# A change to a kernel

A Trainium2 kernel in Tile. Each change is traced through the code before it is run; then its result is given, and at the end why.

## The inputs

From the reference program:

~~~python
D_MODEL = 1024
BATCH = 1
SEQ = 1024
DEPTH = 1
DEC_BATCH = 8
DEC_SEQ = 8
PAST_LEN = 8192
PAGE_SIZE = 128
SSD_EXPAND = 2
SSD_WIDTH = SSD_EXPAND * D_MODEL
SSD_HEAD_DIM = 64
SSD_HEADS = SSD_WIDTH // SSD_HEAD_DIM
SSD_GROUPS = 8
SSD_HEADS_PER_GROUP = SSD_HEADS // SSD_GROUPS
SSD_STATE = 128
SSD_CONV = 4
SSD_CHUNK = 128
SSD_CONV_DIM = SSD_WIDTH + 2 * SSD_GROUPS * SSD_STATE
S5_WIDTH = D_MODEL
S5_GROUP_SIZE = 16
S5_GROUPS = S5_WIDTH // S5_GROUP_SIZE
S5_STATE = 64
DT_MIN = 0.001
DT_MAX = 0.1
NORM_EPS = 1e-6
PROJ_SIZES = (SSD_WIDTH, SSD_CONV_DIM, SSD_HEADS, S5_WIDTH, S5_WIDTH, D_MODEL, D_MODEL)
PROJ_DIM = sum(PROJ_SIZES)
kernel_name = 'hybrid_ssd_s5_gated_decode_step'
_first_inputs = setup_inputs
_narrow_inputs = setup_inputs
~~~

The reference program's inputs, by name, type and shape:

~~~text
x_prompt: float32 [1, 1024, 1024]
x_sample: float32 [8, 8, 1024]
state_conv: float32 [1, 8, 3, 4096]
state_ssm: float32 [1, 8, 32, 64, 128]
state_s5_re: float32 [1, 8, 64, 64]
state_s5_im: float32 [1, 8, 64, 64]
norm_w: float32 [1, 1024]
w_in: float32 [1, 1024, 10272]
conv_w: float32 [1, 4, 4096]
conv_b: float32 [1, 4096]
dt_bias: float32 [1, 32]
A_log: float32 [1, 32]
D_ssd: float32 [1, 32]
ssd_norm_w: float32 [1, 2048]
w_down_ssd: float32 [1, 2048, 1024]
lam_re: float32 [1, 64, 64]
lam_im: float32 [1, 64, 64]
log_dt: float32 [1, 64]
B_re: float32 [1, 64, 64, 16]
B_im: float32 [1, 64, 64, 16]
C_re: float32 [1, 64, 16, 64]
C_im: float32 [1, 64, 16, 64]
D_s5: float32 [1, 1024]
w_glu: float32 [1, 1024, 1024]
b_glu: float32 [1, 1024]
w_down_s5: float32 [1, 1024, 1024]
w_out: float32 [1, 1024, 1024]
final_norm_w: float32 [1024]
~~~

## The kernel

This version passes the check below. Parts that the changes do not touch are left out, as marked.

~~~python
import math
from contextlib import ExitStack
from itertools import chain
import numpy as np
import concourse.bacc as bacc
import concourse.bass as bass
import concourse.tile as tile
from concourse import mybir
from concourse.bass_utils import run_bass_kernel_spmd
F32 = mybir.dt.float32
F32R = mybir.dt.float32r
I32 = mybir.dt.int32
AF = mybir.ActivationFunctionType
ALU = mybir.AluOpType
MUL, ADD, SUB, MAX, MIN = ALU.mult, ALU.add, ALU.subtract, ALU.max, ALU.min
P = 128
TOK = 1088
BLOCKS = ((0, 512), (512, 288), (800, 288))
HALF, QTR = 544, 272
RAW, SQ = 4, 5
RATE_S5 = 1.57
BEFORE = (0, 0, 0, 0, 0, 0, 1, 1, 1, 1, 1, 1, 1, 1, 1, 1, 1, 1)
BESIDE = (2, 1, 1, 1, 2, 1, 1, 2, 1, 1, 3, 1, 2, 1, 1, 0, 2, 1)
AFTER = (2, 1, 2, 2, 1, 2, 2, 1, 2, 2, 1, 2, 3, 0, 0)
WARM = 8
EPS = 1e-6
NOSYNC = mybir.DependencyInfo(mybir.DependencyClass.NoSync, mybir.DependencyReason.DATA)
NEG = -1e30
STORES = {2: ((0, 2), (2, 4), (4, 6), (6, 8)), 5: ((0, 1), (5, 6), (1, 3), (6, 7), (3, 5), (7, 8))}
W_GLU, W_DS5, W_DSSD, W_OUT = 80, 88, 96, 112
C_ID, C_TRI, C_NEG, C_STRI, C_SNEG, C_SBLK, C_EYE, C_ONE, C_R4, C_S3, C_S4 = 0, 128, 256, 384, 448, 512, 576, 592, 720, 724, 728
NCONST = 760
K_NW, K_CW, K_CB, K_SNW, K_BG, K_DS, K_D5, K_DTB, K_AL, K_FW = 0, 8, 136, 168, 184, 192, 208, 216, 248, 280
NPACK = 288
class Ordered:
    def __init__(self, tc, engine):
        self.tc, self.engine, self.last, self.filler = tc, engine, None, None
        self.every, self.count = 1, 0
    def __getattr__(self, name):
        f = getattr(self.engine, name)
        def call(*args, **kw):
            ins = f(*args, **kw).ins
            if self.last is not None:
                self.tc.add_manual_dep(ins, self.last.name, NOSYNC, reason="order")
            self.last = ins
            self.count += 1
            if self.filler and self.count % self.every == 0:
                filler, self.filler = self.filler, None
                next(filler, None)
                self.filler = filler
        return call
class Kernel:
    def __init__(self, ctx, tc, a):
        self.ctx, self.tc, self.a, self.nc = ctx, tc, a, tc.nc
        self.n = 0
        self.pe = Ordered(tc, tc.nc.tensor)
        self.sync0 = Ordered(tc, tc.nc.sync)
        self.side = []
        self.credit = 0.0
        self.sums = self.s0 = None
    def pool(self, name, side=None, **kw):
        p = self.tc.tile_pool(name=name, bufs=1, side=side, reuse_waits="tile", **kw)
        return p
    def name(self, s):
        self.n += 1
        return f"{s}_{self.n}"
    def t(self, pool, shape, tag, bufs=1, dt=F32):
        return pool.tile(shape, dt, tag=tag, bufs=bufs, name=self.name(tag))
    def mm(self, *args, **kw):
        self.pe.matmul(*args, **kw)
    def tr(self, *args):
        self.pe.transpose(*args)
    def psum(self, tag):
        bufs = {"d": 3, "t": 2, "y": 2, "s": 1}[tag]
        return self.pp.tile([P, 512], F32, tag=tag, bufs=bufs, name=self.name("ps" + tag))
# ... lines 76 to 78 left out
        V.tensor_scalar(y.bitcast(I32), v.bitcast(I32), 1, None, op0=ALU.logical_shift_right)
# ... lines 80 to 84 left out
        for _ in range(3):
# ... lines 86 to 91 left out
    def rsqrt(self, pool, v, shape, tag, V=None):
        for y in self.rsqrt_steps(pool, v, shape, tag, V or self.nc.vector):
            pass
        return y
    def weights(self, idx, sync=None, S=None, V=None, cut=0):
        nc = self.nc
        raw = self.t(self.wp, [P, 8, P], "raw", 2)
        hi = self.t(self.wp, [P, 8, P], "whi", 2, F32R)
        lo = self.t(self.wp, [P, 8, P], "wlo", 2, F32R)
        (sync or nc.sync).dma_start(raw, self.a["wt"][idx])
        if S is None:
            for part in (slice(0, cut), slice(cut, 8)) if cut else (slice(0, 8),):
                self.split([x[:, part] for x in (hi, lo, raw)], nc.scalar, nc.vector)
        return hi, lo, raw
    @staticmethod
    def split(w, S, V):
        hi, lo, raw = w
        S.copy(hi, raw)
        V.tensor_tensor(lo, raw, hi.bitcast(F32), op=SUB)
    def dense(self, idx, xh, xl, evac, blocks=BLOCKS, w=None, mid=None):
        wh, wl, _ = w or self.weights(idx)
        n = 8
        for bi, (b0, nb) in enumerate(blocks):
            ps = self.psum("d")
            for k in range(n):
                if mid and k == 4:
                    mid()
                for j, (l, m) in enumerate(((wh, xh), (wl, xh), (wh, xl))):
                    self.mm(ps[:, :nb], l[:, k], m[k][:, b0:b0 + nb],
                            start=k == 0 and j == 0, stop=k == n - 1 and j == 2)
            evac(bi, b0, nb, ps[:, :nb])
            yield nb * len(blocks) / TOK if len(blocks) > 1 else 1
    def drive(self, main, rate=0.0):
        for part in main:
            self.credit += next(rate, 1) if hasattr(rate, "__next__") else rate * (part or 1)
            while self.credit >= 1:
                self.credit -= 1
                self.stage()
    def stage(self):
        while self.side:
            try:
                next(self.side[0])
                return True
            except StopIteration:
                self.side.pop(0)
        return False
    def flush(self):
        while self.stage():
            pass
        self.credit = 0.0
    def cmul_steps(self, E, tmp, shape, ore, oim, ar, ai, br, bi, tag="cm"):
        for o, x, y, op in ((ore, br, bi, SUB), (oim, bi, br, ADD)):
            t1 = self.t(tmp, shape, tag + "1")
            t2 = self.t(tmp, shape, tag + "2")
            E.tensor_tensor(t1, ar, x, op=MUL)
            yield
            E.tensor_tensor(t2, ai, y, op=MUL)
            yield
            E.tensor_tensor(o, t1, t2, op=op)
            yield
    def cmul(self, *args, **kw):
        for _ in self.cmul_steps(*args, **kw):
            pass
    def setup(self):
# ... lines 156 to 158 left out
        self.sg = ctx.enter_context(self.pool("stage", side="left"))
        self.pp = ctx.enter_context(self.pool("psum", space=bass.MemoryType.PSUM))
        self.dp = ctx.enter_context(self.tc.tile_pool(name="dram", bufs=1, space=bass.MemoryType.DRAM))
        self.cn = self.t(self.cp, [P, NCONST], "cn")
# ... lines 163 to 169 left out
        for nm, sh in (("cs", [32, TOK]), ("yz", [16, P, TOK]), ("ssq", [8, TOK]), ("rs", [8, TOK]),
                       ("dt", [P, TOK]), ("sz5", [8, P, TOK]), ("ta", [8, P, TOK]), ("tb", [8, P, TOK]), ("mb", [8, P, TOK])):
            self.d[nm] = [self.dp.tile(sh[1:], F32, tag=f"{nm}{i}", name=f"d_{nm}{i}") for i in range(sh[0])] \
                if len(sh) == 3 else self.dp.tile(sh, F32, tag=nm, name=f"d_{nm}")
    def zt(self):
        return self.t(self.sg, [P, 512], "zt", 3)
    def norm_in(self, tiles, dst, V, params):
        nc, a, pk = self.nc, self.a, self.pk
        S, G = Ordered(self.tc, nc.scalar), Ordered(self.tc, nc.gpsimd)
        sync = self.sync0
        self.hh = [self.t(self.hp, [P, TOK], f"hh{k}", dt=F32R) for k in range(8)]
        self.hl = [self.t(self.hp, [P, TOK], f"hl{k}", dt=F32R) for k in range(8)]
        ws, bank, raw = {}, {}, {}
        W = HALF // 4
        nw = lambda k: pk[:, K_NW + k:K_NW + k + 1]
        sl = lambda h: slice(HALF * h, HALF * h + HALF)
        part = lambda h, b: slice(HALF * h + QTR * b, HALF * h + QTR * b + QTR)
        def weight(j, cuts=(0, 8)):
            ws[j] = [self.t(self.wp, [P, 8, P], tag, 2, dt) for tag, dt in (("whi", F32R), ("wlo", F32R), ("raw", F32))]
            for k in zip(cuts, cuts[1:]):
                sync.dma_start(ws[j][2][:, slice(*k)], a["wt"][tiles[j]][:, slice(*k)])
                yield
        def weight_split(j, k0, k1):
            wh, wl, wr = (x[:, k0:k1] for x in ws[j])
            S.copy(wh, wr)
            V.tensor_tensor(wl, wr, wh.bitcast(F32), op=SUB)
        def product(j, h, k):
            wh, wl, _ = ws[j]
            for b in range(2):
                if k == 0:
                    bank[j, h, b] = self.psum("tdyddtyd"[4 * h + 2 * (j % 2) + b])
                for i, (l, m) in enumerate(((wh, self.hh), (wl, self.hh), (wh, self.hl))):
                    self.mm(bank[j, h, b][:, :QTR], l[:, k], m[k][:, part(h, b)], start=k + i == 0, stop=k == 7 and i == 2)
        def pair(j, h, lag):
            for k in range(8 + lag):
                if k < 8:
                    product(j, h, k)
                if k >= lag:
                    product(j + 1, h, k - lag)
                for jj, kk in ((j, k), (j + 1, k - lag)):
                    if kk == 7:
                        for b in range(2):
                            ps = bank[jj, h, b][:, :QTR]
                            if jj < RAW:
                                raw[jj, h, b] = self.t(p0, [P, QTR], "z", 12)
                                S.copy(raw[jj, h, b], ps)
                            else:
                                self.silu_evac(dst[jj], HALF * h + QTR * b, ps)
                yield
        def some(g, n):
            for _ in range(n):
                next(g, None)
        with ExitStack() as st:
            p0 = st.enter_context(self.pool("p0", side="left"))
            wu = self.t(p0, [P, P], "wu")
            G.memset(wu, 0.0)
            on = self.t(p0, [P, 32], "on")
            S.activation(on, wu[:, :32], AF.Copy, bias=1.0)
            acc = [self.psum("s"), None]
            for _ in range(WARM):
                self.mm(acc[0][:, :P], wu, wu, start=True, stop=True)
            xr, sq, half = {}, {}, {}
            rsb = self.t(p0, [P, TOK], "rsb")
            total = [self.t(p0, [P, HALF], "total", 2) for _ in range(2)]
            def load(h, k):
                xr[h, k] = self.t(p0, [P, HALF], "x", 16)
                sync.dma_start(xr[h, k], a["xt"][:, k, sl(h)])
            def split_hi(k, h):
                S.activation(self.hh[k][:, sl(h)], xr[h, k], AF.Copy, scale=nw(k))
            def split_lo(k, h):
                V.scalar_tensor_tensor(self.hl[k][:, sl(h)], xr[h, k], nw(k), self.hh[k][:, sl(h)].bitcast(F32), op0=MUL, op1=SUB)
            def square(k, h, E, into=None):
                t = sq[h, k] = self.t(p0, [P, HALF], "sq", SQ) if k or into is None else into
                if E is S:
                    S.activation(t, xr[h, k], AF.Square)
                else:
                    E.tensor_tensor(t, xr[h, k], xr[h, k], op=MUL)
                if k and into is not None:
                    G.tensor_tensor(into, into, t, op=ADD)
            def add(h, t, first, last):
                if first:
                    acc[h] = acc[h] or self.psum("s")
                for j in range(4):
                    self.mm(acc[h][32 * j:32 * j + 32, :W], on, t[:, W * j:W * j + W], start=first, stop=last)
            def norms(h):
                v = self.t(p0, [P, W], "v")
                V.tensor_scalar(v, acc[h][:, :W], 1.0 / 1024, EPS, op0=MUL, op1=ADD)
                rs = self.rsqrt(p0, v, [P, W], "r", V)
                half[h] = self.t(p0, [P, 4, W], "sq", SQ)
                V.tensor_tensor(half[h], rs.unsqueeze(1).to_broadcast([P, 4, W]),
                                self.cn[:, C_R4:C_R4 + 4].unsqueeze(2).to_broadcast([P, 4, W]), op=MUL)
            def spread(h, b):
                ps = self.psum("s")
                self.mm(ps[:, :QTR], self.ones, half[h][:, 2 * b:2 * b + 2].rearrange("p j w -> p (j w)"), start=True, stop=True)
                S.copy(rsb[:, part(h, b)], ps[:, :QTR])
            def steps(h, b, tag):
                ps = self.psum(tag)[:, :QTR]
                for k in range(8):
                    j = k % 4
                    self.mm(ps[32 * j:32 * j + 32], wd[:, k], xr[h, k][:, QTR * b:QTR * b + QTR], start=k < 4, stop=k > 3)
                o = self.zt()[:, :QTR]
                V.tensor_tensor(o, ps, rsb[:, part(h, b)], op=MUL)
                sync.dma_start(self.d["dt"][:, part(h, b)], o)
            def gates(h, js):
                todo = []
                for j in js:
                    for b in range(2):
                        z, th = raw[j, h, b], self.zt()[:, :QTR]
                        G.tensor_tensor(z, z, rsb[:, part(h, b)], op=MUL)
                        S.activation(th, z, AF.Tanh, scale=0.5)
                        todo.append((z, th, dst[j][:, part(h, b)]))
                        if len(todo) > 1:
                            gate(*todo.pop(0))
                        yield
                gate(*todo.pop())
            def gate(z, th, out):
                V.scalar_tensor_tensor(z, th, 1.0, z, op0=ADD, op1=MUL)
                sync.dma_start(out, z)
            def finish(h):
                def scale(k):
                    (G if h and k in (1, 3, 5, 6, 7) else V).tensor_tensor(xr[h, k], xr[h, k], rsb[:, sl(h)], op=MUL)
                scale(0)
                scale(1)
                for k in range(8):
                    if k < 6:
                        scale(k + 2)
                    split_hi(k, h)
                    split_lo(k, h)
                    yield
            w0 = weight(0, (0, 2, 8))
            sync.dma_start(pk[:, :8], a["pk"][:, :8])
            load(0, 0)
            next(w0)
            load(0, 1)
            next(w0)
            for k in range(2, 8):
                if k == 3:
                    some(weight(1), 1)
                load(0, k)
            sync.dma_start(self.cn, a["cn"])
            sync.dma_start(pk[:, 8:], a["pk"][:, 8:])
            for k in range(8):
                load(1, k)
            wd = self.t(p0, [P, 8, 32], "wd")
            sync.dma_start(wd, a["wdt"])
            split_hi(0, 0)
            weight_split(0, 0, 2)
            split_lo(0, 0)
            split_hi(1, 0)
            split_lo(1, 0)
            weight_split(0, 2, 8)
            for k in range(2, 8):
                if k == 4:
                    S.copy(ws[1][0], ws[1][2])
                split_hi(k, 0)
                split_lo(k, 0)
                if k == 4:
                    V.tensor_tensor(ws[1][1], ws[1][2], ws[1][0].bitcast(F32), op=SUB)
            for k in range(8):
                square(k, 0, S if k in (3, 5, 7) else G, total[0])
            for k in range(8):
                split_hi(k, 1)
                split_lo(k, 1)
            for k in range(4):
                square(k, 1, G, total[1])
            G.tensor_tensor(wd, wd, pk[:, K_NW:K_NW + 8].unsqueeze(2).to_broadcast([P, 8, 32]), op=MUL)
            A = pair(0, 0, 4)
            some(A, 18)
            some(weight(2), 1)
            some(weight(3), 1)
            A = pair(0, 1, 2)
            for k in range(10):
                some(A, 1)
                if k == 2:
                    add(0, total[0], True, True)
                    next(params)
                    V.filler = params
                    norms(0)
                if k in (7, 8):
                    spread(0, k - 7)
                if k == 7:
                    for kk in range(4, 8):
                        square(kk, 1, S if kk % 2 else G)
                    weight_split(2, 0, 2)
                    weight_split(2, 2, 8)
            some(A, 9)
            weight_split(3, 0, 2)
            weight_split(3, 2, 8)
            steps(0, 0, "d")
            A = pair(2, 0, 4)
            gt = gates(0, (0, 1))
            for k in range(12):
                some(A, 1)
                if k == 1:
                    add(1, total[1], True, False)
                    for kk in range(4, 8):
                        add(1, sq[1, kk], False, kk == 7)
                    norms(1)
                some(gt, 1)
                if k in (7, 8):
                    spread(1, k - 7)
                if k == 10:
                    steps(0, 1, "d")
            some(A, 9)
            V.every = 8
            fA = finish(0)
            gt = chain(gates(1, (0, 1)), gates(0, (2, 3)), gates(1, (2, 3)))
            A = pair(2, 1, 4)
            some(weight(4), 1)
            some(weight(5), 1)
            for k in range(12):
                some(A, 1)
                if k in (3, 8):
                    steps(1, k == 8, "s")
                if k == 7:
                    weight_split(4, 0, 2)
                    weight_split(4, 2, 8)
                some(fA, 1)
                some(gt, k < 5)
            some(A, 9)
            weight_split(5, 0, 2)
            weight_split(5, 2, 8)
            V.every = 1
            for _ in finish(1):
                pass
            V.every = 99
            some(gt, 99)
        V.filler = None
        yield
        for h in range(2):
            yield from pair(4, h, 4)
    def decays(self, p):
        nc, pk, cn = self.nc, self.pk, self.cn
        V, S = nc.vector, nc.scalar
        W = 288
        keep = lambda nm, w=W: self.t(p, [P, w], nm)
        self.dt, self.ncs, self.dec = keep("dt"), keep("ncs"), keep("dec")
        self.etot, self.etots = keep("etot", 256), keep("etots", 256)
        dts = self.t(p, [P, 1115], "xc", 8)
        b1, b2 = (self.t(p, [P, TOK], "ysb", 2) for _ in range(2))
        nc.sync.dma_start(dts[:, :TOK], self.d["dt"])
        yield
        ps = self.psum("t")
        for c in range(9):
            n = P if c < 8 else 64
            self.mm(ps[:n, c * 32:(c + 1) * 32], dts[:, c * P:c * P + n], self.cn[:, C_S4:C_S4 + 32], start=True, stop=True)
        dt = self.dt
        bc = lambda c0: pk[:, c0:c0 + 32].unsqueeze(1).to_broadcast([P, 9, 32])
        v3 = lambda x: x.rearrange("p (c h) -> p c h", h=32)
        v, e, s = (b1[:, W * j:W * j + W] for j in range(3))
        s2, q, da = (b2[:, W * j:W * j + W] for j in range(3))
        nc.gpsimd.memset(v[64:, 256:], 0.0)
        V.tensor_tensor(v3(v)[:, :8], v3(ps[:, :W])[:, :8], bc(K_DTB)[:, :8], op=ADD)
        V.tensor_tensor(v[:64, 256:], ps[:64, 256:W], pk[:64, K_DTB:K_DTB + 32], op=ADD)
        V.scalar_tensor_tensor(e, v, -1.0, v, op0=MUL, op1=MAX)
        S.activation(e, e, AF.Exp, scale=-1.0)
        V.tensor_scalar(s, e, 2.0, None, op0=ADD)
        V.reciprocal(s, s)
        V.tensor_tensor(s, s, e, op=MUL)
        V.tensor_tensor(s2, s, s, op=MUL)
        V.tensor_scalar(q, s2, 1.0 / 17, None, op0=MUL)
        for k in (15, 13, 11, 9, 7, 5, 3):
            V.scalar_tensor_tensor(q, q, 1.0 / k, s2, op0=ADD, op1=MUL)
        V.scalar_tensor_tensor(q, q, 1.0, s, op0=ADD, op1=MUL)
        V.tensor_scalar(v, v, 0.0, None, op0=MAX)
        V.scalar_tensor_tensor(dt, q, 2.0, v, op0=MUL, op1=ADD)
        ea = self.t(p, [P, 256], "xdt", 2)[:, :32]
        S.activation(ea, pk[:, K_AL:K_AL + 32], AF.Exp)
# ... lines 438 to 441 left out
        for _ in range(7):
            yield
        row = self.t(p, [32, 1115], "xc", 8)[:, :TOK]
        for c0 in (0, 4):
            ps = self.psum("y")
            for c in range(4):
                cc = c0 + c
                self.mm(ps[:32, c * P:(c + 1) * P], da[:, cc * 32:(cc + 1) * 32], self.tri, start=True, stop=True)
            V.tensor_copy(row[:, c0 * P:c0 * P + 512], ps[:32])
        ps = self.psum("s")
        self.mm(ps[:32, :64], da[:64, 256:], cn[:64, C_STRI:C_STRI + 64], start=True, stop=True)
        V.tensor_copy(row[:, 1024:], ps[:32, :64])
        nc.sync.dma_start(self.d["cs"], row)
        ps = self.psum("t")
        for b in range(2):
            for j in range(4):
                self.mm(ps[32 * j:32 * j + 32, 32 * b:32 * b + 32], cn[:64, C_STRI + 32 * b:C_STRI + 32 * b + 32], da[:64, 256:],
                        start=True, stop=True)
        self.esm = pk[:, K_DTB:K_DTB + 64].rearrange("p (b h) -> p b h", h=32)
        S.activation(pk[:, K_DTB:K_DTB + 64], ps[:, :64], AF.Exp)
        yield
        cs = self.psum("t")
        self.mm(cs[:, :256], self.tri, da[:, :256], start=True, stop=True)
        V.tensor_scalar(self.ncs[:, :256], cs[:, :256], -1.0, None, op0=MUL)
        css = self.psum("t")
        self.mm(css[:64, :32], cn[:64, C_STRI:C_STRI + 64], da[:64, 256:], start=True, stop=True)
        V.tensor_scalar(self.ncs[:64, 256:], css[:64, :32], -1.0, None, op0=MUL)
        tot = self.psum("y")
        self.mm(tot[:, :256], self.ones, da[:, :256], start=True, stop=True)
        S.activation(self.etot, tot[:, :256], AF.Exp)
        V.tensor_tensor(self.dec[:, :256], tot[:, :256], self.ncs[:, :256], op=ADD)
        tots = self.psum("y")
        self.mm(tots[:64, :32], cn[:64, C_SBLK:C_SBLK + 64], da[:64, 256:], start=True, stop=True)
        V.tensor_tensor(self.dec[:64, 256:], tots[:64, :32], self.ncs[:64, 256:], op=ADD)
        S.activation(self.dec[:, :256], self.dec[:, :256], AF.Exp)
        S.activation(self.dec[:64, 256:], self.dec[:64, 256:], AF.Exp)
        ts = self.psum("s")
        self.mm(ts[:, :256], self.ones[:64], dab.rearrange("p b h -> p (b h)"), start=True, stop=True)
        S.activation(self.etots, ts[:, :256], AF.Exp)
        yield
    def conv_tile(self, p, idx, mt, out):
        nc = self.nc
        V, S, G = nc.vector, nc.scalar, nc.gpsimd
# ... lines 485 to 488 left out
        def evac(bi, b0, nb, ps):
            if bi < 2:
                S.copy(xp[:, 3 + b0:3 + b0 + nb], ps)
            else:
                S.copy(xp[:, 3 + b0:1027], ps[:, :224])
                S.copy(sv[:, :, 3:11], ps[:, 224:].rearrange("p (b t) -> p b t", t=8))
                G.tensor_copy(self.cso[:, mt, 0], xp[:, 1024:1027])
                G.tensor_copy(self.cso[:, mt, 1:9], sv[:, :, 8:11])
                xc = self.t(p, [P, 1115], "xc", 8)
                cw = lambda j: self.cwh[:, mt * 4 + j:mt * 4 + j + 1]
                W = 1112
# ... lines 500 to 506 left out
    def gate_tile(self, p, idx, out):
        nc = self.nc
        sz = self.t(p, [P, TOK], "sz", 3)
        out.append(sz)
        def evac(bi, b0, nb, ps):
            th = self.zt()
            nc.scalar.activation(th[:, :nb], ps, AF.Tanh, scale=0.5)
            nc.vector.scalar_tensor_tensor(sz[:, b0:b0 + nb], th[:, :nb], 1.0, ps, op0=ADD, op1=MUL)
        yield from self.dense(idx, self.hh, self.hl, evac)
    def silu_evac(self, dst, b0, ps, sync=None):
        nc, nb = self.nc, ps.shape[1]
        th = self.zt()
        nc.scalar.activation(th[:, :nb], ps, AF.Tanh, scale=0.5)
        nc.vector.scalar_tensor_tensor(th[:, :nb], th[:, :nb], 1.0, ps, op0=ADD, op1=MUL)
        (sync or nc.sync).dma_start(dst[:, b0:b0 + nb], th[:, :nb])
    def silu_out(self, idx, dst, cut=0):
        w = self.weights(idx, cut=cut)
        yield from self.dense(idx, self.hh, self.hl, lambda bi, b0, nb, ps: self.silu_evac(dst, b0, ps), w=w)
    def tanh_out(self, idx, dst):
        nc = self.nc
        def evac(bi, b0, nb, ps):
            th = self.zt()
            nc.scalar.activation(th[:, :nb], ps, AF.Tanh, scale=0.5)
            nc.sync.dma_start(dst[:, b0:b0 + nb], th[:, :nb])
        yield from self.dense(idx, self.hh, self.hl, evac)
    def ssd(self, p, g, xcs, szs):
        nc, a = self.nc, self.a
        V, S, G = nc.vector, nc.scalar, nc.gpsimd
        x0, x1, Bc, Cc = xcs
        def load(g):
            s0 = self.t(p, [P, 8, 256], "s0")
            nc.sync.dma_start(s0, a["s0"][g])
            return s0
        ys = [self.t(p, [P, TOK], "ysb", 2) for _ in range(2)]
        h4 = lambda x: x.rearrange("p (h q) -> p h q", h=4)
        s0 = self.s0 or load(g)
        state = [None]
        chunk = {}
        def prepare(c):
            smp = c == 8
            L = 64 if smp else P
# ... lines 548 to 551 left out
            if smp:
                xs = []
                for src in (x0, x1, Bc, Cc):
# ... lines 555 to 557 left out
                    xs.append(d)
            else:
                xs = [s[:, cl] for s in (x0, x1, Bc, Cc)]
            pt = self.psum("t")
            for j in range(3):
                self.tr(pt[:L, j * P:(j + 1) * P], xs[j], self.ident)
            self.mm(pt[:L, 384:384 + L], xs[2], xs[3], start=True, stop=True)
            m = self.t(p, [P, 4, L], "msk", 2)
            ng = self.cn[:64, C_SNEG:C_SNEG + 64] if smp else self.neg
            V.tensor_tensor(m[:L], ea[:L], ng.unsqueeze(1).to_broadcast([L, 4, L]), op=ADD)
            for h in range(4):
                S.activation(m[:L, h], m[:L, h], AF.Exp, bias=self.ncs[:L, hc + h:hc + h + 1])
            bt = None if smp else (self.t(p, [P, P], "b3", 2, F32R), self.t(p, [P, P], "bt", 2, F32R))
            if not smp:
                S.copy(bt[0], pt[:, 256:384])
                V.tensor_tensor(bt[1], pt[:, 256:384], bt[0].bitcast(F32), op=SUB)
            xdt = self.t(p, [P, 256], "xdt", 2)
# ... lines 575 to 578 left out
            if 0 < c < 8:
                S.activation(ea, ea, AF.Exp)
                G.tensor_tensor(ea, ea, xs[3].unsqueeze(1).to_broadcast([P, 4, L]), op=MUL)
            if not smp:
                xh, xl = self.t(p, [P, 256], "x3", 2, F32R), self.t(p, [P, 256], "xl", 2, F32R)
                S.copy(xh, xd)
                G.tensor_tensor(xl, xd, xh.bitcast(F32), op=SUB)
                xd = xh, xl
            bx = smp and [stack(h, pt[:, 256:384], xd) for h in range(2)]
            chunk[c] = (L, hc, cl, xs, ea, m, bt, xdt, xd, bx)
        def stack(h, bs, xd):
            own, other, last = (slice(32 * q, 32 * q + 32) for q in (h, 1 - h, 2))
            b3, x3 = self.t(p, [P, P], "b3", 2, F32R)[:96], self.t(p, [P, 256], "x3", 2, F32R)[:96]
            S.copy(b3[own], bs[own])
            S.copy(b3[last], bs[own])
            V.tensor_tensor(b3[other], bs[own], b3[own].bitcast(F32), op=SUB)
            S.copy(x3[own], xd[own])
            S.copy(x3[other], xd[own])
            V.tensor_tensor(x3[last], xd[own], x3[own].bitcast(F32), op=SUB)
            bx = self.t(p, [96, 4, P], "bx", 2, F32R)
            V.tensor_tensor(bx, b3.bitcast(F32).unsqueeze(1).to_broadcast([96, 4, P]),
                            self.cn[:96, C_S3:C_S3 + 4].unsqueeze(2).to_broadcast([96, 4, P]), op=MUL)
            return bx, x3
        def earlier():
            C = chunk[8][3][3]
            ps = self.psum("s")
            for b in range(8):
                self.mm(ps[32 * (b % 4):32 * (b % 4) + 32, 256 * (b // 4):256 * (b // 4) + 256],
                        C[:, 32 * (b // 4):32 * (b // 4) + 32], s0[:, b], start=True, stop=True)
            past = self.t(p, [P, 2, 4, 64], "bca", 2)
            V.tensor_tensor(past, ps.rearrange("p (b h q) -> p b h q", b=2, h=4),
# ... lines 610 to 614 left out
        def outputs(c, past=None):
            L, hc, cl, xs, ea, m, bt, xdt, xd, bx = chunk[c]
            smp = c == 8
            for q in range(2):
                yp = self.psum("y")
                two = [(2 * q + hh, yp[64 * hh:64 * hh + 64, :L]) for hh in range(2)]
                hs = lambda h: slice(64 * h, 64 * h + 64)
                for h, o in two:
                    self.mm(o, xdt[:L, hs(h)], m[:L, h], start=True, stop=c == 0)
                if smp:
                    for b in range(2):
                        for h, o in two:
                            self.mm(o[:, 32 * b:32 * b + 32], past[:, b, h],
                                    self.cn[:, :160].rearrange("p (j c) -> p j c", c=40)[:, :, :8], start=False, stop=b == 1)
                elif c > 0:
                    for h, o in two:
                        self.mm(o, state[0][:, hs(h)], ea[:, h], start=False, stop=True)
                V.scalar_tensor_tensor(ys[q][:, cl], xs[q], self.pk[:, K_DS + 2 * g + q:K_DS + 2 * g + q + 1], yp[:, :L], op0=MUL, op1=ADD)
            if not smp:
                sp = self.psum("s")
                for j, (l, m_) in enumerate(((bt[0], xd[0]), (bt[1], xd[0]), (bt[0], xd[1]))):
                    self.mm(sp[:, :256], l, m_, start=j == 0, stop=j == 2)
                new = self.t(p, [P, 256], "st", 2)
                if c == 0:
                    V.tensor_copy(new, sp[:, :256])
                else:
                    V.tensor_tensor(h4(new), h4(state[0]), self.etot[:, hc:hc + 4].unsqueeze(2).to_broadcast([P, 4, 64]), op=MUL)
                    V.tensor_tensor(new, new, sp[:, :256], op=ADD)
# ... lines 643 to 646 left out
        def round_(r):
            bx, x3 = chunk[8][-1][r]
            for tag, b in ((("s", 0), ("t", 2)), (("y", 0), ("y", 2)))[r]:
                sp = self.psum(tag)
                for j in range(2):
                    self.mm(sp[:, 256 * j:256 * j + 256], bx[:, b + j], x3, start=True, stop=True)
                sv = s0[:, 4 * r + b:4 * r + b + 2].rearrange("p b q -> p (b q)")
                V.tensor_tensor(sv, sv, sp, op=ADD)
# ... lines 655 to 666 left out
        nc.sync.dma_start(a["ssm_s"][g], s0)
        self.s0 = load(g + 1) if g < 7 else None
        prepare(0)
        yield
# ... lines 671 to 676 left out
        for q in range(2):
            V.scalar_tensor_tensor(ys[q], ys[q], 0.5, szs[q], op0=MUL, op1=MUL)
            nc.sync.dma_start(self.d["yz"][2 * g + q], ys[q])
            S.activation(xcs[q][:, :TOK], ys[q], AF.Square)
        n = 1 if g < 7 else 2
        if n == 1:
            G.tensor_tensor(xcs[0][:, :TOK], xcs[0][:, :TOK], xcs[1][:, :TOK], op=ADD)
        def sums():
            ps = self.psum("s")
            for j in range(4):
                for q in range(n):
                    self.mm(ps[32 * j:32 * j + 32, :272], self.ones[:, :32], xcs[q][:, 272 * j:272 * j + 272], start=q == 0, stop=q == n - 1)
            r = self.zt()[:, :272]
            S.copy(r, ps[:, :272])
            for j in range(4):
                nc.sync.dma_start(self.d["ssq"][g:g + 1, 272 * j:272 * j + 272], r[32 * j:32 * j + 1])
        self.sums = sums
    def s5_params(self, p, px, V):
        nc, a = self.nc, self.a
        G = nc.gpsimd
# ... lines 697 to 741 left out
        yield
        step, _ = yield from exp(x, 32, "ex1", False)
        ar = tm("ar")
        V.tensor_tensor(ar[:, :32], lr, step, op=MUL)
# ... lines 746 to 750 left out
        yield
        mag, magm1 = yield from exp(ar, 64, "ex2", True)
        two_pi = 2 * np.pi
        c1 = 6.28125
        c2 = float(np.float32(np.floor((two_pi - c1) * 2 ** 22) / 2 ** 22))
        c3 = float(np.float32(two_pi - c1 - c2))
        def reduce(x):
            n = tm("rn", 32)
            V.tensor_scalar(n, x, 1.0 / two_pi, 12582912.0, op0=MUL, op1=ADD)
            yield
            V.tensor_scalar(n, n, 12582912.0, None, op0=SUB)
            yield
            for c in (c1, c2, c3):
                V.scalar_tensor_tensor(x, n, -c, x, op0=MUL, op1=ADD)
                yield
# ... lines 766 to 770 left out
        V.tensor_scalar(h, ang, 0.5, None, op0=MUL)
        yield
        V.tensor_tensor(h2, h, h, op=MUL)
# ... lines 774 to 779 left out
        V.scalar_tensor_tensor(sn, sn, 1.0, h, op0=ADD, op1=MUL)
# ... lines 781 to 787 left out
        V.scalar_tensor_tensor(sin, cs, 1.0, sn, op0=ADD, op1=MUL)
        yield
        V.tensor_scalar(sin, sin, 2.0, None, op0=MUL)
# ... lines 791 to 793 left out
        V.tensor_scalar(cos, cm1, 1.0, None, op0=ADD)
        yield
        a_re, a_im = tm("a_re"), tm("a_im")
        V.tensor_tensor(a_re, mag, cos, op=MUL)
        yield
        V.tensor_tensor(a_im, mag, sin, op=MUL)
# ... lines 800 to 806 left out
        V.tensor_tensor(den, lr, lr, op=MUL)
        yield
        V.tensor_tensor(t2, li, li, op=MUL)
        yield
        V.tensor_tensor(den, den, t2, op=ADD)
# ... lines 812 to 863 left out
    def u_tile(self, p, i):
        nc = self.nc
        S = nc.scalar
        ub = self.t(p, [P, 8, 136], "ub", 1)
        def evac(bi, b0, nb, ps):
            npr = min(nb, 1024 - b0)
            S.copy(ub[:, :, 8 + b0 // 8:8 + (b0 + npr) // 8], ps[:, :npr].rearrange("p (c j) -> p j c", j=8))
            if npr < nb:
                S.copy(ub[:, :, 0:8], ps[:, npr:].rearrange("p (c j) -> p j c", j=8))
                nc.sync.dma_start(self.ud[i].rearrange("(j k) g c -> (k g) j c", j=8), ub)
        yield from self.dense(48 + i, self.hh, self.hl, evac)
    def s5(self, p):
        nc, a = self.nc, self.a
        V, S, G = nc.vector, nc.scalar, nc.gpsimd
        B = [dict() for _ in range(9)]
        def kernels(i):
# ... lines 880 to 882 left out
            gd = self.dp.tile([P, 240], F32, tag=f"gd{i}", name=f"d_gd{i}")
# ... lines 884 to 886 left out
            CA = self.t(p, [P, 2, 4, 9, 16], "CA", 3)
# ... lines 888 to 904 left out
            yield
            kp = self.psum("t")
            for q in range(4):
                for r in range(2):
# ... lines 909 to 915 left out
            for r in range(2):
                ps = self.psum(("t", "s")[r])
                for q in range(4):
                    self.tr(ps[:, q * P:(q + 1) * P], Bs[:, r, q].rearrange("p j k -> p (j k)"), self.ident)
                S.copy(bT[:, r].rearrange("p q m -> p (q m)"), ps)
            yield
            Tp = b["Tp"] = self.t(p, [P, 8, P], "Tp", 2)
            for j in range(8):
                nc.sync.dma_start(Tp[16 * j:16 * j + 16], gd.rearrange("(g k) c -> k g c", g=8)[:, :, 112 - 16 * j:240 - 16 * j])
        def inputs(i):
            b = B[i]
            ps4 = slice(4 * i, 4 * i + 4)
            U = b["U"] = self.t(p, [P, 8, 136], "U", 2)
# ... lines 929 to 937 left out
            for q2 in range(2):
                for r in range(2):
                    ps = self.psum("yt"[q2])
                    for qq in range(2):
                        q = 2 * q2 + qq
                        for e in range(2):
                            self.mm(ps[64 * e:64 * e + 64, 136 * qq:136 * qq + 136], b["bT"][:, r, q, 64 * e:64 * e + 64],
                                    U[:, 2 * q + e], start=True, stop=True)
                    S.copy(bs[:, r, 2 * q2:2 * q2 + 2].rearrange("p q c -> p (q c)"), ps[:, :272])
                yield
            br = self.t(p, [P, 2, 4, P], "br")
# ... lines 949 to 972 left out
        def outputs(i):
# ... lines 974 to 976 left out
            for q in range(4):
                ps = [self.psum("yt"[q % 2]) for _ in range(2)]
                for e in range(2):
                    self.mm(ps[e][:, :136], Tp[:, 2 * q + e], U[:, 2 * q + e], start=True, stop=False)
                for r in range(2):
                    for e in range(2):
                        rs = slice(64 * e, 64 * e + 64)
                        self.mm(ps[e][:, :136], CAf[rs, r, q, 16:], Sb[rs, r, q, :136], start=False, stop=r == 1)
                for e in range(2):
                    S.copy(yb[:, 2 * q + e], ps[e][:, :136])
                yield
            nc.sync.dma_start(self.yd[i], yb)
        def run(g, n=99):
            for _, _ in zip(range(n), g):
                yield
        ker = [kernels(i) for i in range(8)]
        next(ker[0])
        yield
        yield from run(ker[0])
        for i in range(9):
            if i < 8:
                inp = inputs(i)
                next(inp)
                if i < 7:
                    next(ker[i + 1])
                yield
                yield from run(inp, 2)
# ... lines 1004 to 1011 left out
    def gelu_tile(self, p, i):
        nc = self.nc
        V, S = nc.vector, nc.scalar
        yl = self.t(p, [P, 8, 136], "yl", 2)
        nc.sync.dma_start(yl, self.yd[i].rearrange("(i k) g c -> (k g) i c", i=8))
        yg = self.t(p, [P, TOK], "yg", 2)
        S.activation(yg[:, :1024].rearrange("p (c j) -> p j c", j=8), yl[:, :, 8:], AF.Gelu_apprx_tanh)
        S.activation(yg[:, 1024:].rearrange("p (c j) -> p j c", j=8), yl[:, :, :8], AF.Gelu_apprx_tanh)
        S.copy(self.yh[i], yg)
        V.tensor_tensor(self.yl[i], yg, self.yh[i].bitcast(F32), op=SUB)
    def glu(self, p, gh, gl):
        nc, pk = self.nc, self.pk
        V, S, G = nc.vector, nc.scalar, nc.gpsimd
        bh = self.t(p, [P, 8], "bh")
        V.tensor_scalar(bh, pk[:, K_BG:K_BG + 8], 0.5, None, op0=MUL)
        for m in range(8):
# ... lines 1028 to 1032 left out
            def evac(bi, b0, nb, ps):
                sl = slice(b0, b0 + nb)
                t = self.zt()[:, :nb]
                S.activation(t, ps, AF.Tanh, scale=0.5, bias=bh[:, m:m + 1])
                V.scalar_tensor_tensor(t, t, 1.0, sz[:, sl], op0=ADD, op1=MUL)
                S.activation(gh[m][:, sl], t, AF.Copy, scale=0.25)
                V.scalar_tensor_tensor(gl[m][:, sl], t, 0.25, gh[m][:, sl].bitcast(F32), op0=MUL, op1=SUB)
            yield from self.dense(W_GLU + m, self.yh, self.yl, evac)
    def down_s5(self, gh, gl):
        nc = self.nc
        for m in range(8):
            def evac(bi, b0, nb, ps):
                sl = slice(b0, b0 + nb)
                tb = self.zt()[:, :nb]
                nc.sync.dma_start(tb, self.d["tb"][m][:, sl])
                nc.vector.scalar_tensor_tensor(tb, tb, 1.0, ps, op0=ADD, op1=MUL)
                nc.sync.dma_start(self.d["mb"][m][:, sl], tb)
            yield from self.dense(W_DS5 + m, gh, gl, evac)
    def group_norms(self, p):
        nc = self.nc
        V = nc.vector
        v = self.t(p, [P, 68], "gv")
        flat = lambda d: d.rearrange("g t -> (g t)").rearrange("(p c) -> p c", c=68)
        nc.sync.dma_start(v, flat(self.d["ssq"]))
        V.tensor_scalar(v, v, 1.0 / 256, EPS, op0=MUL, op1=ADD)
        r = self.rsqrt(p, v, [P, 68], "gn")
        nc.sync.dma_start(flat(self.d["rs"]), r)
    def yn_block(self, p, t0, hs, ls):
        nc = self.nc
        V, S = nc.vector, nc.scalar
# ... lines 1063 to 1075 left out
    def down_ssd(self, p, t0, yn, mh, ml):
        nc = self.nc
        V, S = nc.vector, nc.scalar
# ... lines 1079 to 1097 left out
    def out_proj(self, p, t0, mh, ml, last):
        nc, a = self.nc, self.a
        V, S, G = nc.vector, nc.scalar, nc.gpsimd
# ... lines 1101 to 1103 left out
        acc, rp = [None, None], {}
        total = [self.t(p, [P, QTR], "fs", 2) for _ in range(2)]
        W = QTR // 4
        todo = []
        sync = Ordered(self.tc, nc.sync)
        if last:
            V, S = Ordered(self.tc, V), Ordered(self.tc, S)
        def add(q, sqs):
            acc[q] = self.psum("y")
            for sq in sqs:
                for j in range(4):
                    self.mm(acc[q][32 * j:32 * j + 32, :W], self.ones[:, :32], sq[:, W * j:W * j + W],
                            start=sq is sqs[0], stop=sq is sqs[-1])
        def norm(q):
            v = self.t(p, [P, W], "fv", 2)
            V.tensor_scalar(v, acc[q][:, :W], 1.0 / 1024, EPS, op0=MUL, op1=ADD)
            for rs in self.rsqrt_steps(p, v, [P, W], "fr", V):
                yield
            ex[q] = self.t(p, [P, 4, W], "fx", 2)
            V.tensor_tensor(ex[q], rs.unsqueeze(1).to_broadcast([P, 4, W]),
                            self.cn[:, C_R4:C_R4 + 4].unsqueeze(2).to_broadcast([P, 4, W]), op=MUL)
        def spread(q):
            rp[q] = self.psum("t")
            self.mm(rp[q][:, :QTR], self.ones, ex[q].rearrange("p j w -> p (j w)"), start=True, stop=True)
# ... lines 1128 to 1142 left out
        ws, ex, first = {}, {}, []
# ... lines 1144 to 1162 left out
            def mid():
                add(*todo.pop())
                first.append(norm(0))
                for _ in zip(range(5), first[0]):
                    pass
            yield from self.dense(None, mh, ml, evac, blocks=((QTR * q, QTR),), w=ws[m], mid=mid if last and (m, q) == (6, 1) else None)
        def end():
            if last:
                spread(0)
                result(0, 2)
            add(*todo.pop())
            for q in (1,) if last else (0, 1):
                for _ in norm(q):
                    pass
                yield
                spread(q)
                result(q, 5)
        self.ending = end()
    def build(self):
# ... lines 1182 to 1185 left out
        self.ud = [self.dp.tile([P, 8, 136], F32, tag=f"ud{i}", name=f"d_ud{i}") for i in range(8)]
        self.yd = [self.dp.tile([P, 8, 136], F32, tag=f"yd{i}", name=f"d_yd{i}") for i in range(8)]
        p = left.enter_context(self.pool("s5", side="left"))
        V = Ordered(self.tc, nc.vector)
# ... lines 1190 to 1198 left out
        py = left.enter_context(self.pool("s5y", side="left"))
# ... lines 1200 to 1281 left out
    same = j[:, None] // 8 == j[None, :] // 8
# ... lines 1283 to 1292 left out
_PERM = (np.arange(8)[:, None, None] * 128 + np.arange(8)[None, None, :] * 16 + np.arange(16)[None, :, None]).reshape(-1)
def _tiles(w):
    K, M = w.shape
    return w.reshape(K // P, P, M // P, P).transpose(2, 1, 0, 3)
def _pairs(v):
    r = v.reshape((32, 2) + v.shape[1:])
    return np.ascontiguousarray(r.transpose((1, 2, 0) + tuple(range(3, r.ndim))).reshape((P, 32) + v.shape[2:]))
# ... lines 1300 to 1339 left out
_OUTS = {"y": (P, 8, TOK), "conv": (P, 32, 9, 3), "ssm_p": (8, P, 256), "ssm_s": (8, P, 8, 256), "s5o": (P, 2, 32, 9)}
def host_out(r):
    y = np.asarray(r["y"]).transpose(2, 1, 0).reshape(TOK, 1024)
    cv = np.asarray(r["conv"]).transpose(2, 3, 1, 0).reshape(9, 3, 4096)
    sp = np.asarray(r["ssm_p"]).transpose(0, 2, 1).reshape(1, 1, 32, 64, P)
    ss = np.asarray(r["ssm_s"]).transpose(2, 0, 3, 1).reshape(1, 8, 32, 64, P)
    s5 = np.asarray(r["s5o"]).reshape(2, 64, 2, 32, 9).transpose(2, 4, 3, 0, 1).reshape(2, 9, 64, 64)
    c = np.ascontiguousarray
    return (c(y[:1024].reshape(1, 1024, 1024)), c(y[1024:].reshape(8, 8, 1024)), c(cv[:1][None]), c(sp),
            c(s5[0, 8:][None]), c(s5[1, 8:][None]), c(cv[1:][None]), c(ss), c(s5[0, :8][None]), c(s5[1, :8][None]))
def build(tc, nc, a, **kw):
    with ExitStack() as ctx:
        Kernel(ctx, tc, a).build(**kw)
def kernel(**inputs):
    arrays = {k: np.ascontiguousarray(v) for k, v in host_in(**inputs).items()}
    nc = bacc.Bacc("TRN2", target_bir_lowering=False, num_devices=1)
    a = {k: nc.dram_tensor(k, v.shape, mybir.dt.from_np(v.dtype), kind="ExternalInput").ap() for k, v in arrays.items()}
    for k, s in _OUTS.items():
        a[k] = nc.dram_tensor(k, s, F32, kind="ExternalOutput").ap()
    with tile.TileContext(nc) as tc:
        build(tc, nc, a)
    r = run_bass_kernel_spmd(nc, [arrays], core_ids=[0])
    return host_out(r.results[0])
~~~

## The check

Each version is built for the chip and then run in the instruction-level simulator with its race detector on. The run must end, and the outputs must be finite and agree with the reference within bounds. A version can fail by a data race, a semaphore race, a deadlock, NaN or inf, wrong values, a read of memory that it has not written, or a refusal by the build. The simulator fills memory that was never written with NaN and refuses most reads of bytes that still belong to an earlier tile. Tile gives a tile its slot at its first write; tiles of one tag take their slots in the order in which the code first writes them, while other ready work may be reordered; a deadlock over slots is found when the kernel is built.

## Change 1, to the kernel above

~~~diff
--- before.py
+++ after.py
@@ -17,7 +17,7 @@
 TOK = 1088
 BLOCKS = ((0, 512), (512, 288), (800, 288))
 HALF, QTR = 544, 272
-RAW, SQ = 4, 5
+RAW, SQ = 4, 7
 RATE_S5 = 1.57
 BEFORE = (0, 0, 0, 0, 0, 0, 1, 1, 1, 1, 1, 1, 1, 1, 1, 1, 1, 1)
 BESIDE = (2, 1, 1, 1, 2, 1, 1, 2, 1, 1, 3, 1, 2, 1, 1, 0, 2, 1)
@@ -212,7 +212,10 @@
                             ps = bank[jj, h, b][:, :QTR]
                             if jj < RAW:
                                 raw[jj, h, b] = self.t(p0, [P, QTR], "z", 12)
-                                S.copy(raw[jj, h, b], ps)
+                                if jj < 2:
+                                    S.copy(raw[jj, h, b], ps)
+                                else:
+                                    V.tensor_tensor(raw[jj, h, b], ps, rsb[:, part(h, b)], op=MUL)
                             else:
                                 self.silu_evac(dst[jj], HALF * h + QTR * b, ps)
                 yield
@@ -230,7 +233,6 @@
                 self.mm(acc[0][:, :P], wu, wu, start=True, stop=True)
             xr, sq, half = {}, {}, {}
             rsb = self.t(p0, [P, TOK], "rsb")
-            total = [self.t(p0, [P, HALF], "total", 2) for _ in range(2)]
             def load(h, k):
                 xr[h, k] = self.t(p0, [P, HALF], "x", 16)
                 sync.dma_start(xr[h, k], a["xt"][:, k, sl(h)])
@@ -238,19 +240,14 @@
                 S.activation(self.hh[k][:, sl(h)], xr[h, k], AF.Copy, scale=nw(k))
             def split_lo(k, h):
                 V.scalar_tensor_tensor(self.hl[k][:, sl(h)], xr[h, k], nw(k), self.hh[k][:, sl(h)].bitcast(F32), op0=MUL, op1=SUB)
-            def square(k, h, E, into=None):
-                t = sq[h, k] = self.t(p0, [P, HALF], "sq", SQ) if k or into is None else into
-                if E is S:
-                    S.activation(t, xr[h, k], AF.Square)
-                else:
-                    E.tensor_tensor(t, xr[h, k], xr[h, k], op=MUL)
-                if k and into is not None:
-                    G.tensor_tensor(into, into, t, op=ADD)
-            def add(h, t, first, last):
-                if first:
-                    acc[h] = acc[h] or self.psum("s")
-                for j in range(4):
-                    self.mm(acc[h][32 * j:32 * j + 32, :W], on, t[:, W * j:W * j + W], start=first, stop=last)
+            def square(k, h):
+                sq[h, k] = self.t(p0, [P, HALF], "sq", SQ)
+                S.activation(sq[h, k], xr[h, k], AF.Square)
+            def add(h, ks):
+                acc[h] = acc[h] or self.psum("s")
+                for k in ks:
+                    for j in range(4):
+                        self.mm(acc[h][32 * j:32 * j + 32, :W], on, sq[h, k][:, W * j:W * j + W], start=k == 0, stop=k == 7)
             def norms(h):
                 v = self.t(p0, [P, W], "v")
                 V.tensor_scalar(v, acc[h][:, :W], 1.0 / 1024, EPS, op0=MUL, op1=ADD)
@@ -275,7 +272,8 @@
                 for j in js:
                     for b in range(2):
                         z, th = raw[j, h, b], self.zt()[:, :QTR]
-                        G.tensor_tensor(z, z, rsb[:, part(h, b)], op=MUL)
+                        if j < 2:
+                            V.tensor_tensor(z, z, rsb[:, part(h, b)], op=MUL)
                         S.activation(th, z, AF.Tanh, scale=0.5)
                         todo.append((z, th, dst[j][:, part(h, b)]))
                         if len(todo) > 1:
@@ -287,7 +285,7 @@
                 sync.dma_start(out, z)
             def finish(h):
                 def scale(k):
-                    (G if h and k in (1, 3, 5, 6, 7) else V).tensor_tensor(xr[h, k], xr[h, k], rsb[:, sl(h)], op=MUL)
+                    V.tensor_tensor(xr[h, k], xr[h, k], rsb[:, sl(h)], op=MUL)
                 scale(0)
                 scale(1)
                 for k in range(8):
@@ -325,51 +323,50 @@
                 split_lo(k, 0)
                 if k == 4:
                     V.tensor_tensor(ws[1][1], ws[1][2], ws[1][0].bitcast(F32), op=SUB)
-            for k in range(8):
-                square(k, 0, S if k in (3, 5, 7) else G, total[0])
+                if k > 4:
+                    square(k - 5, 0)
             for k in range(8):
                 split_hi(k, 1)
                 split_lo(k, 1)
-            for k in range(4):
-                square(k, 1, G, total[1])
+                if k < 5:
+                    square(k + 3, 0)
             G.tensor_tensor(wd, wd, pk[:, K_NW:K_NW + 8].unsqueeze(2).to_broadcast([P, 8, 32]), op=MUL)
             A = pair(0, 0, 4)
-            some(A, 18)
+            some(A, 10)
+            add(0, range(4))
+            some(A, 2)
+            add(0, range(4, 8))
+            some(A, 9)
+            norms(0)
             some(weight(2), 1)
             some(weight(3), 1)
-            A = pair(0, 1, 2)
-            for k in range(10):
+            A = pair(0, 1, 4)
+            for k in range(8):
+                square(k, 1)
+            for k in range(12):
                 some(A, 1)
-                if k == 2:
-                    add(0, total[0], True, True)
-                    next(params)
-                    V.filler = params
-                    norms(0)
-                if k in (7, 8):
-                    spread(0, k - 7)
+                if k in (6, 7):
+                    spread(0, k - 6)
                 if k == 7:
-                    for kk in range(4, 8):
-                        square(kk, 1, S if kk % 2 else G)
                     weight_split(2, 0, 2)
                     weight_split(2, 2, 8)
+                if k in (8, 10):
+                    add(1, range(2 * k - 16, 2 * k - 12))
             some(A, 9)
             weight_split(3, 0, 2)
             weight_split(3, 2, 8)
-            steps(0, 0, "d")
+            next(params)
+            V.filler = params
+            norms(1)
             A = pair(2, 0, 4)
             gt = gates(0, (0, 1))
             for k in range(12):
                 some(A, 1)
-                if k == 1:
-                    add(1, total[1], True, False)
-                    for kk in range(4, 8):
-                        add(1, sq[1, kk], False, kk == 7)
-                    norms(1)
-                some(gt, 1)
-                if k in (7, 8):
-                    spread(1, k - 7)
-                if k == 10:
-                    steps(0, 1, "d")
+                if k in (3, 5):
+                    steps(0, k == 5, "d")
+                if k in (8, 9):
+                    spread(1, k - 8)
+                some(gt, k < 5)
             some(A, 9)
             V.every = 8
             fA = finish(0)
@@ -389,7 +386,6 @@
             some(A, 9)
             weight_split(5, 0, 2)
             weight_split(5, 2, 8)
-            V.every = 1
             for _ in finish(1):
                 pass
             V.every = 99
~~~

### Trace

1. The hunks in order.
 - `SQ` goes 5 to 7: the slot count of tag "sq" in `p0`.
 - `pair` evacuation: for jj 2 and 3 the PSUM bank is multiplied by `rsb` on V into tag "z", instead of an S copy.
 - `total` (2 tiles of [P, 544]) is removed.
 - `square` now always allocates "sq" and always runs on S. `add(h, ks)` accumulates all eight squares in `acc[h]`, bank tag "s".
 - `gates`: V scales only j < 2.
 - `finish`: all scaling is on V.
 - Schedule: `square(k-5, 0)` for k = 5..7, `square(k+3, 0)` for k = 0..4; `add(0, ...)` inside the first pair; `norms(0)` after it; all eight `square(k, 1)` before the loop over `pair(0, 1, 4)`; spreads at k = 6, 7; `add(1, ...)` at k = 8, 10; `norms(1)` after the loop; `steps` and `spread(1, .)` move; the filler starts later.
 - `V.every = 1` is removed before `finish(1)`.

2. Space and operands. Two `total` tiles leave (2 x 2176 bytes a partition) and two "sq" slots arrive (2 x 2176), so the sum does not move. `V.tensor_tensor(raw[jj, h, b], ps, rsb[...], op=MUL)` has one PSUM input and an SBUF output, which the Trainium skill's PSUM page allows to VectorE: at most one tensor input from PSUM.

3. Who writes `rsb` before the new read? For (jj 2, h 0) the evacuation is at k = 7 of `pair(2, 0, 4)`, and `spread(0, 0)` and `spread(0, 1)` are in the earlier loop. For h = 1 it is in `pair(2, 1, 4)`, after `spread(1, 0)` and `spread(1, 1)` at k = 8, 9 of the loop before. The code order is right, and Tile makes the waits.

4. Tag "z", 12 slots. Jobs 0 and 1 over both halves give 8 tiles, jobs 2 and 3 of h = 0 give 4, so 12. The 13th comes in `pair(2, 1, 4)` at k = 7. `some(gt, k < 5)` gives `gates(0, (0, 1))` five nexts: four yields and the last `gate`. That frees the four tiles of jobs 0 and 1, h = 0. It closes.

5. Accumulation in `add`. `start=k == 0`, `stop=k == 7`, four quadrants, each with its own group at partitions 32j. Bank "s" is not shared with product banks, whose tags are t, d and y. A `first_mm` clears only its own bank and quadrants, so the groups survive the split into `range(4)` and `range(4, 8)`.

6. Tag "sq" over half 0, seven slots. First writes on S: sq[0,0], sq[0,1], sq[0,2] in the first loop, sq[0,3]..sq[0,6] with k = 0..3 of the second, which makes seven. sq[0,7] at k = 4 is the eighth. Does it block S for ever? It needs sq[0,0] free, which needs `add(0, range(4))` on PE. PE before that has `product(0, 0, 0..7)` and `product(1, 0, 0..5)`. Their operands are `hh`, `hl` of half 0 and the splits of weights 0 and 1, all issued on S and V before `square(7, 0)`. Their banks t, d, y, d are fresh, and "s" is already `acc[0]`. So PE reaches the add, sq[0,0] is released and S goes on. This place closes.

7. Tag "sq" after that. `half[h] = self.t(p0, [P, 4, W], "sq", SQ)` is unchanged and belongs to the same tag. First writes in code order: sq[0,0..7] (8 tiles), half[0] in `norms(0)` (9th), sq[1,0]..sq[1,7] (10th to 17th), half[1] (18th). `add(0, range(4, 8))` lets go of all of half 0. Then half[0] plus sq[1,0]..sq[1,5] hold 1 + 6 = 7 slots. `square(6, 1)` is the first without a slot.

8. What can release a slot for `square(6, 1)`?
 - half[0]: its readers are the matmuls of `spread(0, 0)`, columns `2 * b:2 * b + 2` with b = 0, and `spread(0, 1)` with b = 1. The tile is released after both.
 - sq[1,0]..sq[1,3]: read by `add(1, range(0, 4))` at k = 8. sq[1,4] and sq[1,5] are read at k = 10.
 On PE the chain `Ordered` gives spread(0,0) at k = 6, spread(0,1) at k = 7, add(1, 0..3) at k = 8. Every release therefore needs the matmul of `spread(0, 1)`.

9. What does `spread(0, 1)` need? It takes `self.psum("s")`, and `bufs = {"d": 3, "t": 2, "y": 2, "s": 1}`. The single "s" bank holds the tile of `spread(0, 0)`, whose last reader is `S.copy(rsb[:, part(h, b)], ps[:, :QTR])`. The bank is free only after that copy.

10. Where does that copy sit on S? `S` in `norm_in` is `Ordered(self.tc, nc.scalar)`, and each call gets a dependency on the call before it. The loop `for k in range(8): square(k, 1)` comes before the loop that calls `spread(0, 0)` at k = 6. So S has square(6,1), square(7,1), then later the copy. The scheduler may not lift the copy over them, and the Trainium skill's PSUM page states that the ScalarE queue is strict FIFO.

11. The ring: `square(6, 1)` waits for a slot, which waits for the `spread(0, 1)` matmul; that waits for bank "s"; that waits for the copy of `spread(0, 0)` on S; that is ordered behind `square(6, 1)`. Could another order of first writes break it? Tiles of a tag are first written in code order, and half[0] has to be written before `spread(0, 0)` in any case. Could a slot of half 0 remain uncounted? Seven is the full count with all eight of those already released. No edge depends on timing or on an unprinted line: `rsqrt` in `norms(0)` uses its own tags, and its result `half[0]` is allocated in printed code.

12. The old arrangement differs at exactly this point: `square(kk, 1, ...)` for kk 4..7 was issued at k == 7 after `spread(0, 0)`, so its S entries stood behind that copy. This explains why fewer slots sufficed there, and it does not carry over.

13. Remaining places. The filler now starts before `norms(1)` and is stepped less often; where `params` is drained is in the left-out part of build, so nothing is concluded. `wd` is scaled on G before `steps(0, 0, "d")`. `steps(0, ...)` at k = 3 and 5 reads `rsb` of half 0 and `xr[0, k]` before `finish(0)` scales it, in code order, so the values match.

14. Weighing: the ring in step 11 is certain on every schedule and is met while slots are assigned, before any value is computed. No other fault was found in printed lines. The forecast is a deadlock over the "sq" slots and the one "s" bank, found when the kernel is built.

Verdict before the run: it deadlocks (chance of passing: 3 in 100).

### Result

The version deadlocked.

~~~text
DeadlockException: Deadlock detected!
Tile sq_78_460 (needed by I-461, InstActivation from kernel.py::42) is waiting for a slot of tag 'sq' of pool 'p0' (bufs=7); all of that tag's slots are held by sq_65_438, sq_72_448, sq_73_450, sq_74_452, sq_75_454, sq_76_456, sq_77_458.
Tile pss_87_547 (needed by I-548, InstMatmult from kernel.py::42) is waiting for a slot of tag 's' of pool 'psum' (bufs=1); all of that tag's slots are held by pss_84_528.
If the tiles on a line above must be live at the same time, raise bufs= for their tag or give some of them another tag.
  line 1355, in kernel: with tile.TileContext(nc) as tc:
~~~

## Trying a fix

Step 11 found this ring. `sq_78_460` is `square(6, 1)`; the holders are `half[0]` (`sq_65_438`) and `sq[1,0]` to `sq[1,5]` (`sq_72_448` to `sq_77_458`). `pss_87_547` is `spread(0, 1)`, behind `pss_84_528` of `spread(0, 0)`. The last two squares must follow both copies and `add(1, range(4))`.

~~~diff
--- before.py
+++ after.py
@@ -342,5 +342,5 @@
             some(weight(3), 1)
             A = pair(0, 1, 4)
-            for k in range(8):
+            for k in range(6):
                 square(k, 1)
             for k in range(12):
@@ -353,4 +353,7 @@
                 if k in (8, 10):
                     add(1, range(2 * k - 16, 2 * k - 12))
+                if k == 8:
+                    square(6, 1)
+                    square(7, 1)
             some(A, 9)
             weight_split(3, 0, 2)
~~~

Six squares and `half[0]` fill the seven slots. Both spreads and the first four sums of half 1 then release five, before `square(6, 1)` and `square(7, 1)` are issued; `add(1, range(4, 8))` at k = 10 still follows them. No space is added. The printed users of "z", "zt", "d" and "s" close in code order. The remaining risk is the later start and slower stepping of `params`, whose draining is left out. Chance of passing: 79 in 100.

The patched version passed the check.

The pass bears out the ring and leaves no other fault in the check's way; it was not run on a chip. The patch cures it, at the price of issuing two squares later. "The last two squares must follow both copies and `add(1, range(4))`" is too strict: `square(6, 1)` needs only the copy of `spread(0, 0)` ahead of it, `square(7, 1)` both copies. `SQ = 9` would also hold `half[0]` and eight squares, if space allows.

## Why change 1 failed

The deciding rule is one order of first writes per tag plus a NoSync edge between successive calls of an `Ordered` engine; it comes from the check's description and the code. Before the change, squares 1 to 3 of half 1 drained into `total[1]` through adds on G, so `half[0]` and squares 4 to 7 needed five slots, exactly `SQ`, and no square had to wait for `spread(0, 1)`.

On a chip. The build stops while the instructions are being ordered, so no program exists and nothing reaches a chip.

The trace in hindsight. The forecast was right, by the true cause; steps 7 to 11 decided it. Step 12 is false in its reason: "This explains why fewer slots sufficed there". In the earlier kernel `half[0]` and squares 4 to 7 of half 1 equalled `SQ` = 5, so they would have fitted even ahead of the copy. Step 13 rightly left `params` open, since its draining is in lines left out. No second fault was named, and the patched version met none. Its pass settles the slot counts of steps 4 and 6 for the build, where a deadlock over slots is found.

To carry over. When work is moved ahead on an `Ordered` engine, count the live tiles of its tag at that point, including others that share the tag such as `half[h]`; for each one without a slot, check that at least one release still to come needs no instruction queued behind it on the same engine, neither directly nor by way of another tag whose slots are all held, such as a single-buffer PSUM tag.
